# A change to a kernel

A Trainium2 kernel in raw Bass. Each change is traced through the code before it is run; then its result is given, and at the end why.

## The inputs

From the reference program:

~~~python
D_MODEL = 1024
BATCH = 1
SEQ = 1024
DEPTH = 1
DEC_BATCH = 8
DEC_SEQ = 4
PAST_LEN = 2048
PAGE_SIZE = 128
RW_HEADS = 8
RW_HEAD_DIM = 64
RW_WIDTH = RW_HEADS * RW_HEAD_DIM
DECAY_LORA = 64
A_LORA = 64
GATE_LORA = 128
RW_PROJ = 3 * RW_WIDTH + DECAY_LORA + A_LORA + GATE_LORA
RW_SPLITS = (RW_WIDTH, 2 * RW_WIDTH, 3 * RW_WIDTH, 3 * RW_WIDTH + DECAY_LORA, 3 * RW_WIDTH + DECAY_LORA + A_LORA)
LNX_EPS = 64e-5
MLA_HEADS = 8
QK_NOPE = 64
QK_ROPE = 32
V_DIM = 64
Q_LORA = 384
KV_LORA = 256
MLA_WIDTH = MLA_HEADS * V_DIM
MLA_PROJ = Q_LORA + KV_LORA + QK_ROPE
MLA_SCALE = (QK_NOPE + QK_ROPE) ** -0.5
ROPE_THETA = 10000.0
Q_BLOCK = 128
IN_PROJ = MLA_PROJ + RW_PROJ
MIX_WIDTH = RW_WIDTH + MLA_WIDTH
N_MEM = 256
MEM_HEADS = 4
MEM_HEAD_DIM = D_MODEL // MEM_HEADS
MEM_SCALE = MEM_HEAD_DIM ** -0.5
D_FF = 2816
CONV_W = 3
NORM_EPS = 1e-6
kernel_name = 'hymba_rwkv7_mla_memory_convffn_step'
~~~

The reference program's inputs, by name, type and shape:

~~~text
x_prompt: float32 [1, 1024, 1024]
x_sample: float32 [8, 4, 1024]
cache_mla_latent: float32 [1, 160, 128, 256]
cache_mla_krope: float32 [1, 160, 128, 32]
cache_mem_k: float32 [1, 8, 256, 4, 256]
cache_mem_v: float32 [1, 8, 256, 4, 256]
state_rwkv: float32 [1, 8, 8, 64, 64]
state_rwkv_shift: float32 [1, 8, 1792]
state_ffn_conv: float32 [1, 8, 2, 5632]
page_table: int32 [8, 16]
mem_prompt: float32 [1, 256, 1024]
g_mix: float32 [1, 1024]
w_in: float32 [1, 1024, 2464]
q_norm_g: float32 [1, 384]
kv_norm_g: float32 [1, 256]
w_uq: float32 [1, 384, 768]
w_ukv: float32 [1, 256, 1024]
g_mla_out: float32 [1, 512]
rw_mu: float32 [1, 1792]
rw_w0: float32 [1, 512]
rw_w2: float32 [1, 64, 512]
rw_a0: float32 [1, 512]
rw_a2: float32 [1, 64, 512]
rw_g2: float32 [1, 128, 512]
rw_k_k: float32 [1, 512]
rw_k_a: float32 [1, 512]
rw_r_k: float32 [1, 8, 64]
rw_lnx_g: float32 [1, 512]
rw_lnx_b: float32 [1, 512]
w_o: float32 [1, 1024, 1024]
g_mem_q: float32 [1, 1024]
g_mem_kv: float32 [1, 1024]
w_mq: float32 [1, 1024, 1024]
w_mk: float32 [1, 1024, 1024]
w_mv: float32 [1, 1024, 1024]
w_mo: float32 [1, 1024, 1024]
g_ffn: float32 [1, 1024]
w_up: float32 [1, 1024, 5632]
conv_w: float32 [1, 3, 5632]
conv_b: float32 [1, 5632]
w_down: float32 [1, 2816, 1024]
g_final: float32 [1024]
~~~

## The kernel

This version passes the check below. Parts that the changes do not touch are left out, as marked.

~~~python
from contextlib import ExitStack
import numpy as np
import concourse.bass as bass
from concourse import mybir
F32 = mybir.dt.float32
FR = mybir.dt.float32r
I32 = mybir.dt.int32
ALU = mybir.AluOpType
ACT = mybir.ActivationFunctionType
AX = mybir.AxisListType.X
P = 128
D = 1024
TP, NB, TSEQ = 1024, 8, 4
TS = NB * TSEQ
T = TP + TS
C3 = T // 3
DK = D // P
NH, HD = 8, 64
NOPE, ROPE = 64, 32
QL, KVL = 384, 256
QK, KK = QL // P, KVL // P
MLA_PROJ = QL + KVL + ROPE
RWP = 3 * 512 + 64 + 64 + 128
RWK = RWP // P
# ... lines 25 to 31 left out
FK = FF // P
# ... lines 33 to 36 left out
MSCALE = MD ** -0.5
NEG = -1e30
VEC = {}
# ... lines 40 to 43 left out
    VEC[_name] = _n
# ... lines 45 to 53 left out
RWM = 3 * P
# ... lines 55 to 74 left out
    rw = np.zeros((P, 2 * RWM), np.float32)
# ... lines 76 to 81 left out
    half = ROPE // 2
    inv = (np.float32(1) / (np.float32(10000.0) ** (np.arange(half, dtype=np.float32) / np.float32(half)))).astype(np.float32)
# ... lines 84 to 95 left out
    def __init__(self, eng, sem, base=0):
        self.eng, self.sem, self.n, self.base = eng, sem, 0, base
# ... lines 98 to 102 left out
    def __init__(self, nc, ctx, io):
        self.nc, self.ctx, self.io = nc, ctx, io
        self.sems = []
        self.psum = ctx.enter_context(nc.psum_tensor("psum", [P, 8 * 512], F32))
        self.bank = [self.psum[:, i * 512:(i + 1) * 512] for i in range(8)]
    def sb(self, ctx, name, shape, dt=F32):
        return ctx.enter_context(self.nc.sbuf_tensor(name, shape, dt))
    def at(self, base, name, shape, dt=F32, words=0):
        return self.nc.alloc_sbuf_tensor_at(name, shape, dt, offset=base + 4 * words)
    def sem(self, name):
        self.sems.append(self.nc.alloc_semaphore(name=name))
        return self.sems[-1]
# ... lines 115 to 127 left out
    def vec(self, name, k, p0=0, p1=P):
        c = VEC[name] + k
        return self.vecs[p0:p1, c:c + 1]
    def mask(self, name, w=P, rows=P):
        return self.masks[0:rows, MK[name]:MK[name] + w]
def third(ap, n):
    return ap[:, n * C3:(n + 1) * C3]
def rms_stage(k, name, src, nk, gain, dst, eps_d, T_=T, cols=(C3, 3)):
    nc = k.nc
    cw, cn = cols
    sq_done, sum_done, rt_done, rc_done, sq_free = [k.sem(f"{name}_{s}") for s in ("sq", "sum", "rt", "rc", "sqfree")]
    with ExitStack() as ctx:
        sq = k.sb(ctx, f"{name}_sq", [P, 2, T_])
# ... lines 141 to 172 left out
def memory_keys_stage(k, name, w, nk, n_m, rhs, epilogue, engine="vector", cols=(C3, 3), m_of=None, after=None, ahead=2):
# ... lines 174 to 176 left out
    made, taken = k.sem(f"{name}_made"), k.sem(f"{name}_taken")
    wv = w.rearrange("(k p) m -> p k m", p=P)
    m_of = m_of or (lambda m: m)
    with ExitStack() as ctx:
        slot = k.sb(ctx, f"{name}_slot", [P, 2, nk, P])
        with nc.Block() as block:
# ... lines 183 to 186 left out
                def step(m, j):
                    sp.wait_ge(made, cn * (m - 1))
                    sp.dma_start(slot[:, j], wv[:, :, bass.ds(m_of(m) * P, P)]).then_inc(w_in[j], 16)
# ... lines 190 to 197 left out
                def step(i, m, j):
                    pe.wait_ge(w_in[j], 16 * (i + 1))
                    pe.wait_ge(taken, m + 1)
                    for n in range(cn):
                        for kk in range(nk):
                            mm = pe.matmul(k.bank[3 * j + n][:, 0:cw], slot[:, j, kk, :], rhs(kk, n),
                                           start=(kk == 0), stop=(kk == nk - 1))
                        if n < cn - 1:
                            mm.then_inc(made, 1)
                    mm.then_inc(made, 1)
# ... lines 208 to 212 left out
            def take(eng):
                eng.sem_inc(taken, 2)
                def step(m, j):
                    for n in range(cn):
                        eng.wait_ge(made, cn * m + n + 1)
                        last = epilogue(eng, m, j, n, k.bank[3 * j + n][:, 0:cw])
                    last.then_inc(taken, 1)
# ... lines 220 to 230 left out
class Norm:
    def __init__(self, k, name, src, gain, H, L, full, sq, acc, plain=(), src_wait=None, bank=5):
        self.bank = k.bank[bank:bank + 3]
        self.k, self.src, self.gain, self.H, self.L, self.full, self.sq, self.acc = k, src, gain, H, L, full, sq, acc
        self.plain, self.src_wait, self.n = plain, src_wait, len(src)
        self.S = {x: k.sem(f"{name}_{x}") for x in ("sq", "added", "sums", "root", "inv", "full", "high", "low",
                                                    "plain_high", "plain_low")}
    def act(self, act):
        k, S = self.k, self.S
# ... lines 240 to 247 left out
        for n in range(3):
            act.wait_ge(S["sums"], n + 1)
            act.activation(third(self.acc, n), self.bank[n][:, 0:C3], ACT.Sqrt, bias=k.mask("eps", 1),
                           scale=1.0 / (self.n * P)).then_inc(S["root"], 1)
# ... lines 252 to 257 left out
    def pe(self, pe):
        k, S = self.k, self.S
        pe.wait_ge(S["added"], self.n - 1)
        for n in range(3):
            pe.matmul(self.bank[n][:, 0:C3], k.mask("ones"), third(self.acc, n), start=True, stop=True).then_inc(S["sums"], 1)
    def wait_parts(self, pe, n):
        if self.plain:
            pe.wait_ge(self.S["plain_low"], len(self.plain))
        pe.wait_ge(self.S["low"], self.n * (n + 1))
    def dve(self, dve):
        k, S, o = self.k, self.S, len(self.plain)
# ... lines 269 to 275 left out
            dve.tensor_tensor(self.acc, a, self.sq[:, i % 2, :], ALU.add).then_inc(S["added"], 1)
# ... lines 277 to 279 left out
        def low(j):
# ... lines 281 to 295 left out
class RowScale:
    def __init__(self, k, name):
        self.k, self.S = k, {x: k.sem(f"{name}_{x}") for x in ("sums", "root", "inv")}
    def pe(self, pe):
        for n in range(3):
            pe.matmul(self.k.bank[5 + n][:, 0:C3], self.k.mask("ones"), third(self.k.acc, n), start=True, stop=True)\
              .then_inc(self.S["sums"], 1)
    def act(self, act):
        for n in range(3):
            act.wait_ge(self.S["sums"], n + 1)
            act.activation(third(self.k.acc, n), self.k.bank[5 + n][:, 0:C3], ACT.Sqrt, bias=self.k.mask("eps", 1),
                           scale=1.0 / D).then_inc(self.S["root"], 1)
    def dve(self, dve):
        for n in range(3):
            dve.wait_ge(self.S["root"], n + 1)
            dve.reciprocal(third(self.k.acc, n), third(self.k.acc, n)).then_inc(self.S["inv"], 1)
        dve.wait_ge(self.S["inv"], 3)
class NextInput:
    def __init__(self, k, name, gain, H, L, sq):
        self.k, self.gain, self.H, self.L, self.sq = k, gain, H, L, sq
        self.S = {x: k.sem(f"{name}_{x}") for x in ("high", "squared", "low", "added")}
    def act(self, act, m):
        x = self.k.x[:, bass.ds(m, 1), :]
        act.activation(self.H[:, bass.ds(m, 1), :], x, ACT.Copy, scale=self.k.vecs[:, bass.ds(VEC[self.gain] + m, 1)])\
           .then_inc(self.S["high"], 1)
        act.activation(self.sq[:, :].unsqueeze(1), x, ACT.Square).then_inc(self.S["squared"], 1)
    def start(self, dve):
        dve.memset(self.k.acc[:, :], 0.0).then_inc(self.S["added"], 1)
    def dve(self, dve, m):
        x = self.k.x[:, bass.ds(m, 1), :]
        dve.wait_ge(self.S["high"], m + 1)
        dve.scalar_tensor_tensor(self.L[:, bass.ds(m, 1), :], x, self.k.vecs[:, bass.ds(VEC[self.gain] + m, 1)],
                                 self.H[:, bass.ds(m, 1), :].bitcast(F32), ALU.mult, ALU.subtract).then_inc(self.S["low"], 1)
# ... lines 329 to 340 stand in the diff
    w_high, w_low, made, taken = [k.sem(f"{name}_{s}") for s in ("w_high", "w_low", "made", "taken")]
    def pairs(eng, lo, step):
        with eng.Fori(lo // 2, n_m // 2) as i:
            for j in range(2):
                step(i, 2 * i + j, j)
        if n_m % 2:
            step(n_m // 2, n_m - 1, 0)
    with ExitStack() as ctx:
        slot = k.sb(ctx, f"{name}_slot", [P, 2, DK * P])
        part = k.sb(ctx, f"{name}_part", [P, 2, 2, DK * P], FR)
        with nc.Block() as block:
            @block.sync
            def _(sp):
                for dst, src, sem in first:
                    sp.dma_start(dst, src).then_inc(sem, 16)
                for j in range(2):
                    sp.dma_start(slot[:, j], w[j]).then_inc(w_in[j], 16)
                for dst, src, sem in then:
                    sp.dma_start(dst, src).then_inc(sem, 16)
                def load(i, m, j):
                    sp.wait_ge(w_low, m - 1)
                    sp.dma_start(slot[:, j], w[bass.ds(m, 1)].rearrange("a p n -> p (a n)")).then_inc(w_in[j], 16)
                pairs(sp, 2, load)
            @block.gpsimd
            def _(pool):
                def divide(i, m, j, free=True):
# ... lines 367 to 369 left out
                    pool.tensor_tensor(part[:, j, 0], slot[:, j], k.mask("ones", 1).broadcast_to([P, D]), ALU.mult).then_inc(w_high, 1)
                    pool.wait_ge(w_high, m + 1)
                    pool.tensor_tensor(part[:, j, 1], slot[:, j], part[:, j, 0].bitcast(F32), ALU.subtract).then_inc(w_low, 1)
                divide(0, 0, 0, False)
                divide(0, 1, 1, False)
# ... lines 375 to 399 stand in the diff
                for count, ep in groups:
                    def step(m, j):
                        for n in range(3):
                            eng.wait_ge(made, 3 * (m0 + m) + n + 1)
                            last = ep(eng, m, n, k.bank[3 * j + n][:, 0:C3])
                        last.then_inc(taken, 1)
                        if nxt:
                            nxt.dve(eng, m)
                    if count > 1:
                        with eng.Fori(0, count // 2) as i:
                            for a in range(2):
                                step(2 * i + a, (m0 + a) % 2)
                    if count % 2:
                        step(count - 1, (m0 + count - 1) % 2)
# ... lines 414 to 421 stand in the diff
                    rows.act(act)
                if nxt:
                    def following(i, m, j):
                        act.wait_ge(taken, m + 3)
                        nxt.act(act, m)
# ... lines 427 to 434 stand in the diff
                    rows.dve(dve)
                if nxt:
                    nxt.start(dve)
                drain(dve)
                if after:
                    after(dve, made)
def load_stage(k):
    nc, io = k.nc, k.io
    s_load = k.sem("s_load")
    with nc.Block() as block:
        @block.sync
        def _(sp):
            sp.dma_start(k.masks[:, :], io["masks"]).then_inc(s_load, 16)
            sp.dma_start(k.vecs[:, :], io["vecs"]).then_inc(s_load, 16)
            sp.wait_ge(s_load, 32)
def scaled(k, dst):
    def ep(eng, m, n, ps):
        return eng.tensor_tensor(dst[:, bass.ds(m, 1), n * C3:(n + 1) * C3], ps.unsqueeze(1),
                                 third(k.acc, n).unsqueeze(1), ALU.mult)
# ... lines 454 to 460 stand in the diff
    def rope_key(dve, made):
        dve.memset(k.rw[:, :, T:TR], 0.0).then_inc(s_zero, 1)
        dve.wait_ge(s_rot, 16)
        own = Chain(dve, s_kr)
        for n in range(3):
            dve.wait_ge(made, 3 * n_main + n + 1)
            c, ps = slice(n * C3, (n + 1) * C3), k.bank[3 * (n_main % 2) + n]
            own(dve.tensor_tensor(k.krope[64:96, c], ps[64:96, 0:C3], k.rot[64:96, 0, c], ALU.mult))
            own(dve.tensor_tensor(u[64:96, c], ps[96:128, 0:C3], k.rot[96:128, 1, c], ALU.mult))
            own(dve.tensor_tensor(k.krope[64:96, c], k.krope[64:96, c], u[64:96, c], ALU.add))
            own(dve.tensor_tensor(k.krope[64:96, c], k.krope[64:96, c], k.acc[64:96, c], ALU.mult))
    sq = k.rw[:, 0:2, 0:T]
# ... lines 473 to 503 stand in the diff
GSUM = [sum(GROUPS[:i + 1]) for i in range(TILES)]
NG = GSUM[-1]
def mla_prompt_stage(k, cq_low, qabs, qrope):
    nc, io = k.nc, k.io
    S = {n: k.sem(f"mp_{n}") for n in (
        "w_high", "w_low", "q_made", "k_made", "v_made", "ukt_made", "qabs_made", "q_taken", "qr_cos", "qr_sin", "qr_taken",
        "k_taken", "v_taken", "ukt_taken", "qabs_taken", "s_made", "maxed", "m_ready", "e_done", "r_done",
        "t_made", "t_taken", "o_made", "o_taken", "ot_made", "ot_taken", "kr_there", "out")}
    w_in = [k.sem(f"mp_w{j}") for j in range(2)]
    cq, lat = k.cqkv[:, 0:QK, :], k.cqkv[:, QK:QK + KK, :]
    B, QH, UKV = k.bank, NOPE + ROPE, 2 * HD
    with ExitStack() as ctx:
# ... lines 516 to 531 left out
        with nc.Block() as block:
# ... lines 533 to 556 left out
                    pool.tensor_tensor(uqp[:, j, 0], uq[:, j], k.mask("ones", 1).broadcast_to([P, QK * P]), ALU.mult)\
# ... lines 558 to 726 left out
            def _(dve):
# ... lines 728 to 739 left out
                def piece(h, j, p):
# ... lines 741 to 752 left out
                    elif p == 7:
                        dve.wait_ge(S["qabs_made"], h + 1)
                        for kk in range(KK):
                            last = dve.tensor_copy(
# ... lines 757 to 790 left out
def mla_sample_stage(k, free_y, free_cq, qabs, qrope):
    nc, io = k.nc, k.io
# ... lines 793 to 795 left out
    S = {n: k.sem(f"ms_{n}") for n in (
        "pg", "w", "kr0", "q_there", "t_made", "t_taken", "s_made", "s_copied", "s_taken", "n_made", "n_masked", "new_taken",
        "maxed", "m_ready", "e_done", "r_done", "pt_made", "pt_taken", "x_made", "x_taken", "o_made", "o_taken", "ot_made", "ot_taken", "uv_made")}
    LOADED = (0, 1, 3, 4, 6), (2, 5, 7)
    k_in = [[[k.sem(f"ms_k{e}{j}{g}") for g in range(NGP)] for j in range(2)] for e in "sp"]
    loads = [[2 * sum(n % 8 in mine for n in range(GP * g, GP * (g + 1))) for g in range(NGP)] for mine in LOADED]
    B = k.bank
    lat = k.cqkv[:, QK:QK + KK, :]
# ... lines 804 to 810 stand in the diff
        qb = k.sb(ctx, "ms_qb", [P, 2, KK, R])
        qrb = k.sb(ctx, "ms_qrb", [ROPE, 2, R])
        krn = k.sb(ctx, "ms_krn", [ROPE, 2, TSEQ])
        newT = k.sb(ctx, "ms_newT", [P, 2, KK, TSEQ])
        new = k.sb(ctx, "ms_new", [TSEQ, KVL])
# ... lines 816 to 831 left out
        def load_keys(eng, e):
            eng.wait_ge(S["pg"], 16)
# ... lines 834 to 843 left out
            with eng.Fori(1, NB // 2) as i:
                for j in range(2):
                    eng.wait_ge(S["o_made"], 2 * i + j - 1)
                    load(2 * i + j, j)
        with nc.Block() as block:
# ... lines 849 to 855 stand in the diff
            @block.gpsimd
            def _(pool):
                load_keys(pool, 1)
# ... lines 859 to 905 left out
                def step(b, j, before):
                    transposes(b, j, 0)
                    if before:
                        scores(b - 1, 1 - j, NGP - 1)
                        new_tokens(b - 1, 1 - j)
                    transposes(b, j, 1)
                    scores(b, j, 0)
                    if before:
                        probabilities(b - 1, 1 - j)
                    transposes(b, j, 2)
                    if before:
                        outputs(b - 1, 1 - j)
                    scores(b, j, 1)
                    if before:
                        turn_outputs(b - 1)
                    transposes(b, j, 3)
                    scores(b, j, 2)
# ... lines 923 to 939 left out
            def _(act):
# ... lines 941 to 956 left out
                def copy_outputs(b):
                    act.wait_ge(S["ot_made"], b + 1)
                    for kk in range(KK):
                        last = act.activation(olT[:, kk, :, bass.ds(b, 1), :],
                                              o_tr[:, kk * R:(kk + 1) * R].rearrange("p (h t) -> p h t", h=NH), ACT.Copy)
                    last.then_inc(S["ot_taken"], 1)
                def step(b, j, before):
                    act.activation(qb[:, j, :, :], qabs[:, :, bass.ds(b, 1), :, :].rearrange("p k b h t -> p k (b h t)"),
                                   ACT.Copy).then_inc(S["q_there"], 1)
                    act.activation(qrb[:, j, :], qrope[:, bass.ds(b, 1), :, :].rearrange("p b h t -> p (b h t)"),
                                   ACT.Copy).then_inc(S["q_there"], 1)
                    act.activation(krn[:, j, :], kr0[:, bass.ds(b * TSEQ, TSEQ)], ACT.Copy).then_inc(S["q_there"], 1)
                    act.activation(newT[:, j, :, :], lat[:, :, bass.ds(TP + b * TSEQ, TSEQ)], ACT.Copy)\
                       .then_inc(S["q_there"], 1)
                    copy_keys(b, j, 0)
                    copy_keys(b, j, 1)
                    if before:
                        exponential(b - 1, 1 - j)
                        copy_probabilities(b - 1)
                    copy_keys(b, j, 2)
                    if before:
                        copy_outputs(b - 1)
                    copy_keys(b, j, 3)
# ... lines 980 to 982 left out
                    copy_outputs(b)
                batches(act, step, tail)
# ... lines 985 to 990 stand in the diff
                    dve.reduce_max(gmax[:, g:g + 1], B[5][0:R, :], AX).then_inc(S["s_taken"], 1)
                def maximum(b, j):
                    dve.wait_ge(S["n_made"], b + 1)
                    dve.tensor_tensor(sc[:, j, PAST:], new_sc, k.mask("new_causal", TSEQ, R), ALU.add).then_inc(S["n_masked"], 1)
# ... lines 995 to 1002 left out
                def divide(b, j):
                    dve.wait_ge(S["e_done"], b + 1)
                    dve.reciprocal(stat[:, 3:4], stat[:, 2:3]).then_inc(S["r_done"], 1)
# ... lines 1006 to 1013 left out
                def step(b, j, before):
                    if before:
                        scores(b - 1, 1 - j, NGP - 1)
                        maximum(b - 1, 1 - j)
                        divide(b - 1, 1 - j)
                    scores(b, j, 0)
                    if before:
# ... lines 1021 to 1027 stand in the diff
                    divide(b, j)
                    new_probabilities(b)
                    take_outputs(b)
                batches(dve, step, tail)
                dve.wait_ge(S["uv_made"], 1)
                for j in range(2):
                    dve.tensor_copy(k.mla[j * HD:(j + 1) * HD, :, TP:T],
                                    B[j][j * HD:(j + 1) * HD, 0:4 * TS].rearrange("p (h n) -> p h n", h=4))
def rwkv_prep_stage(k, c, a, kk, keep):
# ... lines 1037 to 1072 stand in the diff
                        if i >= 2:
                            pe.wait_ge(S["z_taken"], i - 1)
                        pe.matmul(B[i % 2][:, 0:C3], w2[0:64, q * P:(q + 1) * P], third(rw[0:64, 12, 0:T], n),
                                  start=True, stop=True).then_inc(S["z_made"], 1)
                        if i >= 2:
# ... lines 1078 to 1083 stand in the diff
                        mm = pe.matmul(B[4 + n][32 * q:32 * q + 32, 0:C3], k.mask("pick", 32), third(tmp[:, q % 2, :], n),
                                       start=True, stop=True)
                    mm.then_inc(S["ss_made"], 1)
                for q in range(G):
                    for n in range(3):
                        i = 3 * q + n
                        pe.wait_ge(S["inv"], 3)
                        if i >= 4:
                            pe.wait_ge(S["bc_taken"], i - 3)
                        pe.matmul(B[i % 4][:, 0:C3], k.masks[32 * q:32 * q + 32, MK["spread"]:MK["spread"] + P],
# ... lines 1094 to 1100 stand in the diff
                for q in range(G):
                    for n in range(3):
                        i = 3 * q + n
                        act.wait_ge(S["z_made"], i + 1)
                        act.activation(c[:, q, 1 + n * C3:1 + (n + 1) * C3], B[i % 2][:, 0:C3], ACT.Tanh,
                                       bias=hb[:, q:q + 1], scale=0.5).then_inc(S["z_taken"], 1)
# ... lines 1107 to 1112 stand in the diff
                        act.wait_ge(S["ss_made"], q - 1)
                    act.activation(tmp[:, q % 2, :], kk[:, q, 0:T], ACT.Square).then_inc(S["sq"], 1)
                act.wait_ge(S["ss_made"], G)
                for n in range(3):
                    act.activation(tmp[:, 0, n * C3:(n + 1) * C3], B[4 + n][:, 0:C3], ACT.Sqrt).then_inc(S["root"], 1)
# ... lines 1118 to 1139 stand in the diff
                w = -0.5 * float(np.exp(-0.5))
                for q in range(G):
                    dve.wait_ge(S["z_taken"], 3 * (q + 1))
                    dve.wait_ge(S["a_taken"], 3 * (q + 1))
                    own(dve.tensor_scalar(c[:, q, 1:1 + T], c[:, q, 1:1 + T], w, w, ALU.mult, ALU.add))
                    own(dve.tensor_tensor_scan(c[:, q, 1:1 + TR], keep[:, :], c[:, q, 1:1 + TR], 0.0, ALU.mult, ALU.add))
                    own(dve.tensor_scalar(a[:, q, 0:T], a[:, q, 0:T], 0.5, 0.5, ALU.mult, ALU.add))
                for n in range(3):
                    t = tmp[:, 0, n * C3:(n + 1) * C3]
                    dve.wait_ge(S["root"], n + 1)
# ... lines 1150 to 1155 stand in the diff
                        dve.wait_ge(S["bc_made"], 3 * q + n + 1)
                        dve.tensor_tensor(x, x, B[(3 * q + n) % 4][:, 0:C3], ALU.mult).then_inc(S["bc_taken"], 1)
                    t, kq, aq = tmp[:, 1, :], rw[:, 4 + q, 0:T], a[:, q, 0:T]
                    own(dve.tensor_scalar(t, aq, k.vec("rw_k_a", q), k.vec("rw_k_a", q), ALU.mult, ALU.subtract))
                    own(dve.scalar_tensor_tensor(kq, t, 1.0, kq, ALU.add, ALU.mult))
                    dve.wait_ge(S["bc_taken"], 3 * (q + 1))
                    own(dve.tensor_tensor(aq, aq, kk[:, q, 0:T], ALU.mult))
LEVELS = 6
def rwkv_chunk_stage(k, c, b, kk, keep, free_b, free_kk):
    nc, io, rw = k.nc, k.io, k.rw
    B = k.bank
    S = {n: k.sem(f"rc_{n}") for n in (
        "masks", "zero", "prev", "exp", "bd", "a_made", "vt_made", "a_taken", "l_taken", "vt_taken",
        "kkt_taken", "lev_made", "n_taken", "t_taken", "mv_made", "mv_taken", "wt_made", "wt_taken", "sa_made", "sa_taken",
        "o_made", "o_taken", "st_made", "s1", "s_ready", "out",
        "ut_made", "ut_taken", "sb_zero", "sx_made", "sx_taken", "ex", "ns_made", "sum", "ns_done")}
# ... lines 1172 to 1175 left out
    with ExitStack() as ctx:
# ... lines 1177 to 1189 left out
        def pe_common(pe, c_, sl):
            KR, BK = KR_[:, sl], BK_[:, sl]
# ... lines 1192 to 1283 left out
        def scaled(dve, c_, sl, n):
            tok = bass.ds(c_ * CH, CH)
            KR, BK, ex = KR_[:, sl], BK_[:, sl], ex_[:, sl]
            for hh in range(2):
                h, o = slice(hh * CH, (hh + 1) * CH), slice(hh * CH, (hh + 1) * CH)
                if n == 0:
                    ins = dve.tensor_copy(BK[h, :, 2, o], rw[h, 8:12, tok])
# ... lines 1291 to 1330 left out
        with nc.Block() as block:
# ... lines 1332 to 1345 left out
            def _(pe):
                pe.wait_ge(S["zero"], 3)
                def chunk(c_, sl):
                    KR = KR_[:, sl]
# ... lines 1350 to 1416 left out
        G = NCH
# ... lines 1418 to 1510 left out
def rwkv_out_stage(k, y):
    nc, io, rw = k.nc, k.io, k.rw
    B = k.bank
    S = {n: k.sem(f"ro_{n}") for n in ("w", "sig", "gated", "mean", "c_done", "sq", "var", "root", "inv", "rk", "made",
                                       "own", "aff")}
    Y = lambda q, n=None: y[:, q, 1:1 + T] if n is None else y[:, q, 1 + n * C3:1 + (n + 1) * C3]
    G = 4
    with ExitStack() as ctx:
        g2 = k.sb(ctx, "ro_g2", [P, 512])
        sq = k.sb(ctx, "ro_sq", [P, 2, T])
        inv = k.sb(ctx, "ro_inv", [P, T])
# ... lines 1522 to 1602 left out
                        dve.tensor_tensor(Y(q, n), Y(q, n), B[j + 2][:, 0:C3], ALU.mult).then_inc(S["own"], 1)
def residual(k):
    def ep(eng, m, n, ps):
        xs = k.x[:, bass.ds(m, 1), n * C3:(n + 1) * C3].rearrange("p a t -> p (a t)")
        return eng.tensor_tensor(xs, xs, ps, ALU.add)
    return ep
def memory_kv_stage(k, kmT, vm, wv):
    nc, io = k.nc, k.io
    S = {n: k.sem(f"mk_{n}") for n in ("in", "w", "v_made", "v_taken", "out")}
# ... lines 1612 to 1646 left out
    nc, io = k.nc, k.io
    B = k.bank
# ... lines 1649 to 1651 left out
    S = {n: k.sem(f"ma_{n}") for n in names + ("q_there",)}
# ... lines 1653 to 1751 left out
                def step(i, j, next1, next2, next3):
                    turned(i, 0)
                    act.wait_ge(Z["m_ready"], i + 1)
                    act.activation(zpr[:, :], z_s, ACT.Exp, bias=zst[:, 1:2], scale=MSCALE, accum_out=zst[:, 2:3])\
                       .then_inc(Z["e_done"], 1)
                    if next1:
                        exponentials(i + 1, 1 - j)
                    act.wait_ge(Z["t_made"], i + 1)
                    act.activation(zpT[:, :, :].rearrange("p a n -> p (a n)"), z_t, ACT.Copy).then_inc(Z["t_taken"], 1)
                    turned(i, 1)
                    if next3:
                        queries(i + 3, 1 - j)
# ... lines 1764 to 1789 left out
                def step(i, j, next1, next2, next3):
                    dve.wait_ge(Z["s_made"], i + 1)
                    dve.reduce_max(zst[:, 0:1], z_s, AX).then_inc(Z["maxed"], 1)
                    dve.wait_ge(Z["maxed"], i + 1)
                    dve.tensor_scalar(zst[:, 1:2], zst[:, 0:1], -MSCALE, None, ALU.mult).then_inc(Z["m_ready"], 1)
                    if next1:
                        maxima(i + 1, 1 - j)
                    dve.wait_ge(Z["e_done"], i + 1)
                    dve.reciprocal(zst[:, 3:4], zst[:, 2:3]).then_inc(Z["r_done"], 1)
                    dve.wait_ge(Z["r_done"], i + 1)
                    dve.tensor_scalar(zpr[:, :], zpr[:, :], zst[:, 3:4], None, ALU.mult).then_inc(Z["p_scaled"], 1)
                    if next1:
                        divide(i + 1, 1 - j)
                    cols = bass.ds(i * P, P)
                    put(slice(0, 4), cols, B[6].rearrange("p (c n) -> p c n", c=4), S, 2 * i)
                    put(slice(0, DK), bass.ds(TP + i * TSEQ, TSEQ), z_o.rearrange("p (c n) -> p c n", c=DK), Z, i)
                    put(slice(4, DK), cols, B[7].rearrange("p (c n) -> p c n", c=4), S, 2 * i + 1)
# ... lines 1807 to 1809 left out
def ffn_stage(k, H, L, hid, hid_full):
    nc, io = k.nc, k.io
    B = k.bank
# ... lines 1813 to 1816 left out
    S = {n: k.sem(f"ff_{n}") for n in (
        "past_in", "zero", "w_high", "w_low", "up_made", "up_taken", "past", "u_free", "c_first", "c_mid", "c_done", "cap", "tanh",
        "g_done", "hid_full", "hid_high", "hid_low", "down_made", "down_taken",
        "squared", "added", "out")}
    rows = RowScale(k, "nffn")
    w_in = [k.sem(f"ff_w{j}") for j in range(2)]
    DG = 3 * DK
    with ExitStack() as ctx:
# ... lines 1825 to 1834 left out
        with nc.Block() as block:
# ... lines 1836 to 1861 left out
                    pool.tensor_tensor(dst[:, 0], slot[:, j], k.mask("ones", 1).broadcast_to([P, D]), ALU.mult).then_inc(S["w_high"], 1)
# ... lines 1863 to 1943 left out
            def _(dve):
# ... lines 1945 to 1951 left out
                def rows_of(i, q, j):
                    t, w = 2 * i + j, TP - 2 * C3
                    for n in range(3):
                        ps, f = B[(3 * (2 * q + j) + n) % 4], third(k.acc, n)
                        dve.wait_ge(S["up_made"], 3 * t + n + 1)
                        if n < 2:
                            last = dve.tensor_tensor(u[:, j, 2 + n * C3:2 + (n + 1) * C3], ps[:, 0:C3], f, ALU.mult)
                        else:
                            dve.tensor_tensor(u[:, j, 2 + 2 * C3:UP], ps[:, 0:w], f[:, 0:w], ALU.mult)
                            by_batch = lambda ap: ap[:, w:C3].rearrange("p (b n) -> p b n", b=NB)
                            last = dve.tensor_tensor(seg(u[:, j, :], 2), by_batch(ps), by_batch(f), ALU.mult)
                        last.then_inc(S["up_taken"], 1)
                def convolve(i, j):
                    t = 2 * i + j
                    dve.wait_ge(S["c_first"], t + 1)
                    dst = cap[:, bass.ds(i + FK * j, 1), :, :].rearrange("p a s j -> p (a s) j")
# ... lines 1968 to 1979 left out
                def multiply(i, q, buf):
# ... lines 1981 to 1983 left out
                    high, low, full = hid[:, buf, 0, q, :], hid[:, buf, 1, q, :], hid_full[:, buf, 1, q, :]
# ... lines 1985 to 2005 left out
                        dve.tensor_tensor(k.acc, k.acc, cv_[:, m % 2, 0:T], ALU.add).then_inc(S["added"], 1)
                    else:
                        dve.tensor_copy(k.acc, cv_[:, 0, 0:T]).then_inc(S["added"], 1)
# ... lines 2009 to 2027 left out
def final_stage(k, y):
    s, s_full = k.sem("y_out"), k.sem("y_full")
    rows = RowScale(k, "nfin")
# ... lines 2031 to 2046 left out
def program(nc, io):
    with ExitStack() as ctx:
        k = K(nc, ctx, io)
        k.masks = k.sb(ctx, "masks", [P, NMK])
        k.vecs = k.sb(ctx, "vecs", [P, NVEC])
        k.acc = k.sb(ctx, "acc", [P, T])[:, :]
# ... lines 2053 to 2057 left out
        k.rw = k.at(wide, "rw", [P, RWK, TR])
        H, L = k.at(wide, "high", [P, DK, T], FR), k.at(wide, "low", [P, DK, T], FR, words=DK * T)
        full = k.at(wide, "full", [P, DK, T], words=DK * T)
        k.y, k.mla = k.at(mix, "y", [P, 4, 1 + TR]), k.at(mix, "mla", [P, 4, T], words=Y_WORDS)
# ... lines 2062 to 2087 left out
        k.debug("rw", k.y[:, :, 1:1 + T])
        k.x = k.sb(ctx, "x", [P, DK, T])
        s_x = k.sem("x1")
        with ExitStack() as actx:
            spare = start()
# ... lines 2093 to 2103 stand in the diff
            place = lambda name, shape, words: k.at(wide, name, shape, words=DK * T + words)
            kmT, vm = place("kmT", [P, DK, NM], 0), place("vm", [P, 2, D], DK * NM)
            memory_kv_stage(k, kmT, vm, k.at(wide, "mk_wv", [P, DK, D]))
            q = k.at(wide, "q", [P, DK, T])
            linear_stage(k, "mq", io["w_mq"], DK, [(DK, scaled(k, q))], m_high, m_low, rows=RowScale(k, "nmq"))
            memory_attention_stage(k, q, kmT, vm, m_high, m_low, place("ma_q", [P, 2, DK, P], 2 * DK * NM),
                                   place("ma_p", [P, 2, MH, NM], 2 * DK * NM + 2 * D))
            with ExitStack() as octx:
                sq = k.sb(octx, "nffn_tile", [P, T])
                linear_stage(k, "mo", io["w_mo"], DK, [(DK, residual(k))], m_high, m_low,
                             nxt=NextInput(k, "to_ffn", "g_ffn", H, L, sq[:, :]))
# ... lines 2115 to 2127 left out
    io = {}
    for name, a in arrays.items():
        io[name] = nc.dram_tensor(f"in_{name}", a.shape, mybir.dt.from_np(a.dtype), kind="ExternalInput").ap()
    for name, shape in OUTS.items():
        io[name] = nc.dram_tensor(name, shape, F32, kind="ExternalOutput").ap()
# ... lines 2133 to 2135 left out
def kernel(**inputs):
# ... lines 2137 to 2141 left out
    m, rw, rot, keep, batch = tables()
    arrays = {"masks": m, "rwmasks": rw, "rot": rot, "keep": keep, "batchmask": batch}
    arrays["vecs"] = tile(_np.concatenate([x[n].reshape(-1, P) for n in VEC]).T)
# ... lines 2145 to 2152 left out
    arrays["shift0"] = tile(x["state_rwkv_shift"][0].reshape(NB, RWK, P).transpose(2, 1, 0))
# ... lines 2154 to 2160 left out
    key, half = w[:, QL + KVL:MLA_PROJ], ROPE // 2
# ... lines 2162 to 2172 left out
    T_ = lambda a: tile(a.T)
# ... lines 2174 to 2183 left out
~~~

## The check

Each version is built for the chip and then run in the instruction-level simulator with its race detector on. The run must end, and the outputs must be finite and agree with the reference within bounds. A version can fail by a data race, a semaphore race, a deadlock, NaN or inf, wrong values, a read of memory that it has not written, or a refusal by the build. The simulator fills memory that was never written with NaN and refuses most reads of bytes that still belong to an earlier tile. The race detector takes semaphore waits and drains, with what follows from them, as order. Queue order serves between TensorE's matmuls and transposes, except in the row-tile case below; on another engine it does not order a compute instruction's write after an earlier compute instruction's read, whatever the distance. It also counts as data races, when nothing orders them, two engines on one PSUM bank and 32-partition quadrant, reads included; two matmuls from different row tiles of one tiling mode into one bank and quadrant; and two Pool instructions in which different Q7 cores both read or both write the same 16 partitions, the cores being counted from each operand's start partition. A wait on an engine's compute instruction covers its earlier compute instructions. Most reads of SBUF or PSUM bytes last written under another tensor's name are refused, padding included.

## Change 1, to the kernel above

~~~diff
--- before.py
+++ after.py
@@ -329,12 +329,33 @@
         dve.wait_ge(self.S["squared"], m + 1)
         dve.wait_ge(self.S["added"], m + 1)
         dve.tensor_tensor(self.k.acc, self.k.acc, self.sq, ALU.add).then_inc(self.S["added"], 1)
+class TwoParts:
+    def __init__(self, k, name, src, H, L):
+        self.k, self.src, self.H, self.L = k, src, H, L
+        self.S = {x: k.sem(f"{name}_{x}") for x in ("high", "low")}
+    def act(self, act):
+        for n in range(3):
+            for i, (x, g) in enumerate(self.src):
+                act.activation(third(self.H[:, i, :], n), third(x, n), ACT.Copy, scale=1.0 if g is None else g)\
+                   .then_inc(self.S["high"], 1)
+    def dve(self, dve):
+        for n in range(3):
+            for i, (x, g) in enumerate(self.src):
+                dve.wait_ge(self.S["high"], len(self.src) * n + i + 1)
+                dst, x, high = third(self.L[:, i, :], n), third(x, n), third(self.H[:, i, :], n).bitcast(F32)
+                if g is None:
+                    ins = dve.tensor_tensor(dst, x, high, ALU.subtract)
+                else:
+                    ins = dve.scalar_tensor_tensor(dst, x, g, high, ALU.mult, ALU.subtract)
+                ins.then_inc(self.S["low"], 1)
+    def wait_parts(self, pe, n):
+        pe.wait_ge(self.S["low"], len(self.src) * (n + 1))
 def products(pe, ps, w, rhs, nk, inc):
     for kk in range(nk):
         for n, (a, b) in enumerate(((0, 0), (0, 1), (1, 0))):
             mm = pe.matmul(ps, w(a, kk), rhs(b, kk), start=(kk == 0 and n == 0), stop=(kk == nk - 1 and n == 2))
     mm.then_inc(inc, 1)
-def linear_stage(k, name, w, n_m, groups, H, L, norm=None, rows=None, prepare=None, nxt=None, first=(), then=(), after=None,
+def linear_stage(k, name, w, n_m, groups, H, L, rows=None, prepare=None, nxt=None, first=(), then=(), after=None,
                  drain_wait=None):
     nc = k.nc
     w_in = [k.sem(f"{name}_w{j}") for j in range(2)]
@@ -375,25 +396,25 @@
                 pairs(pool, 2, divide)
             @block.tensor
             def _(pe):
-                if norm:
-                    norm.pe(pe)
-                if prepare:
-                    prepare.wait_parts(pe)
-                if rows:
-                    rows.pe(pe)
                 def step(i, m, j):
                     pe.wait_ge(w_low, m + 1)
                     pe.wait_ge(taken, m + 1)
                     for n in range(3):
-                        if norm:
-                            norm.wait_parts(pe, n)
-                        if rows and n == 2:
+                        if prepare and isinstance(m, int) and m == 0:
+                            prepare.wait_parts(pe, n)
+                        if rows and n == 2 and not (isinstance(m, int) and m == 0):
                             pe.wait_ge(rows.S["root"], 3)
                         products(pe, k.bank[3 * j + n][:, 0:C3], lambda a, kk: part[:, j, a, kk * P:(kk + 1) * P],
                                  lambda b, kk: third((H, L)[b][:, kk, :], n), DK, made)
-                pairs(pe, 0, step)
+                if rows and not prepare:
+                    rows.pe(pe)
+                step(0, 0, 0)
+                if rows and prepare:
+                    prepare.wait_squares(pe)
+                    rows.pe(pe)
+                step(0, 1, 1)
+                pairs(pe, 2, step)
             def drain(eng):
-                eng.sem_inc(taken, 2)
                 if drain_wait:
                     eng.wait_ge(*drain_wait)
                 m0 = 0
@@ -414,8 +435,6 @@
                     m0 += count
             @block.scalar
             def _(act):
-                if norm:
-                    norm.act(act)
                 if prepare:
                     prepare.act(act)
                 if rows:
@@ -427,8 +446,7 @@
                     pairs(act, 0, following)
             @block.vector
             def _(dve):
-                if norm:
-                    norm.dve(dve)
+                dve.sem_inc(taken, 2)
                 if prepare:
                     prepare.dve(dve)
                 if rows:
@@ -454,7 +472,7 @@
     return ep
 def proj_stage(k, H, L, x):
     nc, io = k.nc, k.io
-    s_x = [k.sem(f"x0_{i}") for i in range(4)]
+    s_x = [k.sem(f"x0_{i}") for i in range(3)]
     s_rot, s_zero, s_kr = [k.sem(f"kr_{x}") for x in ("rot", "zero", "own")]
     xv = io["x"].rearrange("(k p) t -> p k t", p=P)
     n_main = QK + KK + RWK
@@ -473,31 +491,35 @@
     class Prepare:
         S = {n: k.sem(f"x0_{n}") for n in ("high", "squared", "added", "low")}
         def act(self, act):
-            for i in range(DK):
-                act.wait_ge(s_x[i // 2], 16)
-                act.activation(H[:, i, :], x[:, i, :], ACT.Copy, scale=k.vec("g_mix", i)).then_inc(self.S["high"], 1)
-                if i >= 2:
-                    act.wait_ge(self.S["added"], max(1, i - 2))
-                act.activation(sq[:, i % 2, :], x[:, i, :], ACT.Square).then_inc(self.S["squared"], 1)
+            for n in range(3):
+                act.wait_ge(s_x[n], 16)
+                for i in range(DK):
+                    act.activation(third(H[:, i, :], n), third(x[:, i, :], n), ACT.Copy, scale=k.vec("g_mix", i))\
+                       .then_inc(self.S["high"], 1)
+                    if i >= 2:
+                        act.wait_ge(self.S["added"], (DK - 1) * n + max(1, i - 2))
+                    act.activation(third(sq[:, i % 2, :], n), third(x[:, i, :], n), ACT.Square).then_inc(self.S["squared"], 1)
         def dve(self, dve):
-            for i in range(DK):
-                dve.wait_ge(self.S["high"], i + 1)
-                dve.wait_ge(self.S["squared"], i + 1)
-                dve.scalar_tensor_tensor(L[:, i, :], x[:, i, :], k.vec("g_mix", i), H[:, i, :].bitcast(F32),
-                                         ALU.mult, ALU.subtract).then_inc(self.S["low"], 1)
-                if i >= 1:
-                    if i >= 2:
-                        dve.wait_ge(self.S["added"], i - 1)
-                    dve.tensor_tensor(k.acc, sq[:, 0, :] if i == 1 else k.acc, sq[:, i % 2, :], ALU.add)\
-                       .then_inc(self.S["added"], 1)
-        def wait_parts(self, pe):
-            pe.wait_ge(self.S["low"], DK)
-            pe.wait_ge(self.S["added"], DK - 1)
+            for n in range(3):
+                for i in range(DK):
+                    dve.wait_ge(self.S["squared"], DK * n + i + 1)
+                    dve.wait_ge(self.S["high"], DK * n + i + 1)
+                    dve.scalar_tensor_tensor(third(L[:, i, :], n), third(x[:, i, :], n), k.vec("g_mix", i),
+                                             third(H[:, i, :], n).bitcast(F32), ALU.mult, ALU.subtract).then_inc(self.S["low"], 1)
+                    if i >= 1:
+                        if i >= 2:
+                            dve.wait_ge(self.S["added"], (DK - 1) * n + i - 1)
+                        dve.tensor_tensor(third(k.acc, n), third(sq[:, 0, :] if i == 1 else k.acc, n), third(sq[:, i % 2, :], n),
+                                          ALU.add).then_inc(self.S["added"], 1)
+        def wait_parts(self, pe, n):
+            pe.wait_ge(self.S["low"], DK * (n + 1))
+        def wait_squares(self, pe):
+            pe.wait_ge(self.S["added"], 3 * (DK - 1))
     with ExitStack() as ctx:
         u = k.sb(ctx, "x0_u", [P, T])
         linear_stage(k, "pj", io["w_in"], QK + KK + RWK + 1, [(QK + KK, scaled(k, k.cqkv)), (RWK, scaled(k, k.rw))], H, L,
                      prepare=Prepare(), rows=RowScale(k, "nmix"),
-                     first=[(x[:, 2 * i:2 * i + 2, :], xv[:, 2 * i:2 * i + 2, :], s_x[i]) for i in range(4)],
+                     first=[(x[:, :, n * C3:(n + 1) * C3], xv[:, :, n * C3:(n + 1) * C3], s_x[n]) for n in range(3)],
                      then=[(k.rot[:, :, :].rearrange("p a t -> p (a t)"), io["rot"], s_rot)], after=rope_key)
 TILES = TP // P
 GROUPS = [(i + 4) // 4 for i in range(TILES)]
@@ -804,7 +826,12 @@
     sc = k.at(free_y, "ms_sc", [R, 2, PAST + TSEQ])
     kT = k.at(free_cq, "ms_kT", [P, 2, KK, GC])
     krT = k.at(free_cq, "ms_krT", [ROPE, 2, GC], words=2 * KK * GC)
+    rw = k.rw
+    X = {n: k.sem(f"sh_{n}") for n in ("in", "last", "diff", "first", "shifted", "out")}
     with ExitStack() as ctx:
+        sh0 = k.sb(ctx, "sh_0", [P, RWK, NB])
+        last = k.sb(ctx, "sh_last", [P, RWK, 1 + NB])
+        tmp = k.sb(ctx, "sh_tmp", [P, 2, T])
         pages = k.sb(ctx, "ms_pages", [1, NB * NPG], I32)
         keys = k.sb(ctx, "ms_keys", [P, 2, NPG, LW])
         kr0 = k.sb(ctx, "ms_kr0", [ROPE, TS])
@@ -849,7 +876,11 @@
             @block.sync
             def _(sp):
                 sp.dma_start(pages[:, :], io["pages"]).then_inc(S["pg"], 16)
+                sp.dma_start(sh0[:, :, :], io["shift0"]).then_inc(X["in"], 16)
                 load_keys(sp, 0)
+                sp.wait_ge(X["last"], 2)
+                sp.dma_start(io["o_shift"], last[:, :, :]).then_inc(X["out"], 16)
+                sp.wait_ge(X["out"], 16)
                 for kk in range(KK):
                     sp.dma_start(wuv[:, kk, :, :], io["w_ukv"].rearrange("h p (k m) -> p k h m", k=KK)[:, kk, :, HD:])\
                       .then_inc(S["w"], 16)
@@ -985,6 +1016,19 @@
             @block.vector
             def _(dve):
                 dve.sem_inc(S["s_taken"], 1)
+                dve.tensor_copy(last[:, :, 0:1], rw[:, :, TP - 1:TP]).then_inc(X["last"], 1)
+                dve.tensor_copy(last[:, :, 1:], rw[:, :, TP + TSEQ - 1:T:TSEQ]).then_inc(X["last"], 1)
+                dve.wait_ge(X["last"], 2)
+                dve.wait_ge(X["in"], 16)
+                def shift(m, j):
+                    p, t, one = rw[:, bass.ds(m, 1), :], tmp[:, j, :].unsqueeze(1), bass.ds(m, 1)
+                    dve.tensor_tensor(t[:, :, 1:T], p[:, :, 0:T - 1], p[:, :, 1:T], ALU.subtract).then_inc(X["diff"], 1)
+                    dve.tensor_scalar(t[:, :, 0:1], p[:, :, 0:1], -1.0, None, ALU.mult)
+                    dve.wait_ge(X["diff"], m + 1)
+                    dve.tensor_tensor(t[:, :, TP:T:TSEQ], sh0[:, one, :], p[:, :, TP:T:TSEQ], ALU.subtract).then_inc(X["first"], 1)
+                    dve.wait_ge(X["first"], m + 1)
+                    dve.scalar_tensor_tensor(p[:, :, 0:T], t[:, :, 0:T], k.vecs[:, bass.ds(VEC["rw_mu"] + m, 1)], p[:, :, 0:T],
+                                             ALU.mult, ALU.add).then_inc(X["shifted"], 1)
                 def scores(b, j, g):
                     dve.wait_ge(S["s_made"], NGP * b + g + 1)
                     dve.tensor_copy(sc[:, j, g * GC:(g + 1) * GC], B[5][0:R, :]).then_inc(S["s_copied"], 1)
@@ -1021,7 +1065,12 @@
                         new_probabilities(b - 1)
                         take_outputs(b - 1)
                     scores(b, j, 1)
+                    more = not (isinstance(b, int) and b == NB - 1)
+                    if more:
+                        shift(2 * b, 0)
                     scores(b, j, 2)
+                    if more:
+                        shift(2 * b + 1, 1)
                 def tail(b, j):
                     scores(b, j, NGP - 1)
                     maximum(b, j)
@@ -1037,36 +1086,39 @@
     nc, io, rw = k.nc, k.io, k.rw
     B = k.bank
     S = {n: k.sem(f"rp_{n}") for n in (
-        "in", "w", "own", "zero", "last", "shifted", "half", "tanh", "z_made", "z_taken", "a_made", "a_taken", "kk", "sq", "ss_made",
-        "root", "inv", "bc_made", "bc_taken", "out")}
+        "in", "w", "own", "zero", "half", "tanh", "z_made", "z_taken", "a_made", "a_taken", "kk", "sq", "ss_made",
+        "root", "inv", "bc_made", "bc_taken",
+        "m_squared", "m_added", "m_sums", "m_root", "m_inv")}
     G = 4
     with ExitStack() as ctx:
-        sh0 = k.sb(ctx, "rp_sh0", [P, RWK, NB])
-        last = k.sb(ctx, "rp_last", [P, RWK, 1 + NB])
+        msq = k.sb(ctx, "rp_msq", [P, 2, T])
         tmp = k.sb(ctx, "rp_tmp", [P, 2, T])
         w2 = k.sb(ctx, "rp_w2", [P, 512])
         hb = k.sb(ctx, "rp_hb", [P, 2 * G])
         with nc.Block() as block:
             @block.sync
             def _(sp):
-                sp.dma_start(sh0[:, :, :], io["shift0"]).then_inc(S["in"], 16)
                 sp.dma_start(keep[:, :], io["keep"]).then_inc(S["in"], 16)
                 sp.dma_start(w2[0:64, :], io["rw_w2"]).then_inc(S["w"], 16)
                 sp.dma_start(w2[64:128, :], io["rw_a2"]).then_inc(S["w"], 16)
-                sp.wait_ge(S["last"], 2)
-                sp.dma_start(io["o_shift"], last[:, :, :]).then_inc(S["out"], 16)
-                sp.wait_ge(S["out"], 16)
             @block.gpsimd
             def _(pool):
                 pool.memset(c[:, :, 0:1], 0.0).then_inc(S["zero"], 1)
                 pool.memset(c[:, :, 1 + T:], 0.0).then_inc(S["zero"], 1)
                 pool.memset(a[:, :, T:], 0.0).then_inc(S["zero"], 1)
                 pool.memset(kk[:, :, T:], 0.0).then_inc(S["zero"], 1)
+                for i in range(1, 4):
+                    pool.wait_ge(S["m_squared"], i + 1)
+                    if i >= 2:
+                        pool.wait_ge(S["m_added"], i - 1)
+                    pool.tensor_tensor(k.acc, msq[:, 0, :] if i == 1 else k.acc, msq[:, i % 2, :], ALU.add).then_inc(S["m_added"], 1)
+                pool.wait_ge(S["m_inv"], 3)
+                for i in range(4):
+                    pool.tensor_tensor(k.mla[:, i, :], k.mla[:, i, :], k.acc, ALU.mult)
             @block.tensor
             def _(pe):
                 pe.wait_ge(S["w"], 32)
                 pe.wait_ge(S["tanh"], 1)
-                pe.wait_ge(S["shifted"], RWK)
                 for q in range(G):
                     for n in range(3):
                         i = 3 * q + n
@@ -1078,6 +1130,11 @@
                             pe.wait_ge(S["a_taken"], i - 1)
                         pe.matmul(B[2 + i % 2][:, 0:C3], w2[64:128, q * P:(q + 1) * P], third(rw[64:128, 12, 0:T], n),
                                   start=True, stop=True).then_inc(S["a_made"], 1)
+                pe.wait_ge(S["m_added"], 3)
+                for n in range(3):
+                    if n:
+                        pe.wait_ge(S["m_root"], n)
+                    pe.matmul(B[7][:, 0:C3], k.mask("ones"), third(k.acc, n), start=True, stop=True).then_inc(S["m_sums"], 1)
                 for q in range(G):
                     pe.wait_ge(S["sq"], q + 1)
                     for n in range(3):
@@ -1094,7 +1151,6 @@
                                   third(tmp[32 * q:32 * q + 32, 0, :], n), start=True, stop=True).then_inc(S["bc_made"], 1)
             @block.scalar
             def _(act):
-                act.wait_ge(S["shifted"], 13)
                 act.activation(rw[0:64, 12, 0:T], rw[0:64, 12, 0:T], ACT.Tanh).then_inc(S["tanh"], 1)
                 act.wait_ge(S["half"], 1)
                 act.wait_ge(S["zero"], 4)
@@ -1107,6 +1163,14 @@
                         act.wait_ge(S["a_made"], i + 1)
                         act.activation(a[:, q, n * C3:(n + 1) * C3], B[2 + i % 2][:, 0:C3], ACT.Tanh,
                                        bias=hb[:, G + q:G + q + 1], scale=0.5).then_inc(S["a_taken"], 1)
+                for i in range(4):
+                    if i >= 2:
+                        act.wait_ge(S["m_added"], max(1, i - 2))
+                    act.activation(msq[:, i % 2, :], k.mla[:, i, :], ACT.Square).then_inc(S["m_squared"], 1)
+                for n in range(3):
+                    act.wait_ge(S["m_sums"], n + 1)
+                    act.activation(third(k.acc, n), B[7][:, 0:C3], ACT.Sqrt, bias=k.mask("eps", 1), scale=1.0 / 512)\
+                       .then_inc(S["m_root"], 1)
                 for q in range(G):
                     act.wait_ge(S["kk"], q + 1)
                     if q >= 2:
@@ -1118,22 +1182,10 @@
             @block.vector
             def _(dve):
                 own = Chain(dve, S["own"])
-                dve.wait_ge(S["in"], 32)
-                dve.tensor_copy(last[:, :, 0:1], rw[:, :, TP - 1:TP]).then_inc(S["last"], 1)
-                dve.tensor_copy(last[:, :, 1:], rw[:, :, TP + TSEQ - 1:T:TSEQ]).then_inc(S["last"], 1)
-                dve.wait_ge(S["last"], 2)
-                order = [12] + [m for m in range(RWK) if m != 12]
-                for n, m in enumerate(order):
-                    p, t = rw[:, m, :], tmp[:, n % 2, :]
-                    own(dve.tensor_tensor(t[:, 1:T], p[:, 0:T - 1], p[:, 1:T], ALU.subtract))
-                    dve.tensor_scalar(t[:, 0:1], p[:, 0:1], -1.0, None, ALU.mult)
-                    own(dve.tensor_tensor(t[:, TP:T:TSEQ], sh0[:, m, :], p[:, TP:T:TSEQ], ALU.subtract))
-                    dve.scalar_tensor_tensor(p[:, 0:T], t[:, 0:T], k.vec("rw_mu", m), p[:, 0:T], ALU.mult, ALU.add)\
-                       .then_inc(S["shifted"], 13 if n == 0 else 1)
+                dve.wait_ge(S["in"], 16)
                 own(dve.tensor_scalar(hb[:, 0:G], k.vecs[:, VEC["rw_w0"]:VEC["rw_w0"] + G], 0.5, None, ALU.mult))
                 dve.tensor_scalar(hb[:, G:], k.vecs[:, VEC["rw_a0"]:VEC["rw_a0"] + G], 0.5, None, ALU.mult)\
                    .then_inc(S["half"], 1)
-                dve.wait_ge(S["shifted"], 12 + RWK)
                 for q in range(G):
                     dve.tensor_scalar(kk[:, q, 0:T], rw[:, 4 + q, 0:T], k.vec("rw_k_k", q), None, ALU.mult)\
                        .then_inc(S["kk"], 1)
@@ -1150,6 +1202,9 @@
                     own(dve.tensor_scalar(t, t, 1e-12, None, ALU.max))
                     dve.reciprocal(t, t).then_inc(S["inv"], 1)
                 dve.wait_ge(S["inv"], 3)
+                for n in range(3):
+                    dve.wait_ge(S["m_root"], n + 1)
+                    dve.reciprocal(third(k.acc, n), third(k.acc, n)).then_inc(S["m_inv"], 1)
                 for q in range(G):
                     for n in range(3):
                         x = third(kk[:, q, 0:T], n)
@@ -2093,11 +2148,11 @@
             k.sb(actx, "spare_area", [P, DK * T])
             m_high, m_low = k.at(mix, "m_high", [P, DK, T], FR), k.at(spare, "m_low", [P, DK, T], FR)
             with ExitStack() as octx:
-                sq = k.sb(octx, "nmla_tile", [P, 2, T])
-                norm = Norm(k, "nmla", [k.mla[:, i, :] for i in range(4)], "g_mla_out", H, L, full, sq[:, :, :], k.acc,
-                            plain=[(i, k.y[:, i, 1:1 + T]) for i in range(4)])
-                linear_stage(k, "wo", io["w_o"], DK, [(DK, residual(k))], H, L, norm=norm, drain_wait=(s_x, 16),
-                             nxt=NextInput(k, "to_mq", "g_mem_q", m_high, m_low, sq[:, 0, :]),
+                sq = k.sb(octx, "wo_tile", [P, T])
+                parts = TwoParts(k, "wo_in", [(k.y[:, i, 1:1 + T], None) for i in range(4)]
+                                 + [(k.mla[:, i, :], k.vec("g_mla_out", i)) for i in range(4)], H, L)
+                linear_stage(k, "wo", io["w_o"], DK, [(DK, residual(k))], H, L, prepare=parts, drain_wait=(s_x, 16),
+                             nxt=NextInput(k, "to_mq", "g_mem_q", m_high, m_low, sq[:, :]),
                              then=[(k.x[:, :, :], io["x"].rearrange("(k p) t -> p k t", p=P), s_x)])
             k.debug("x1", k.x[:, :, :])
             k.recycle()
~~~

### Trace

1. Hunks, in order.
 - `TwoParts`: new class; semaphores `high` and `low`; writes H and L by thirds.
 - `linear_stage`: `norm` is gone; PE steps 0 and 1 are peeled; `rows.pe` moves (banks 5 to 7); `sem_inc(taken, 2)` moves to the head of the DVE queue.
 - `proj_stage`: x arrives in three column thirds; `Prepare` runs by thirds over `sq`, `k.acc`, H and L.
 - `mla_sample_stage`: takes over the token shift; new `sh0`, `last`, `tmp`, semaphores `X`, and in-place writes of `rw`.
 - `rwkv_prep_stage`: the shift is removed; the MLA row norm is added on ACT, Pool, PE (bank 7) and DVE, with `msq` and `k.acc`.
 - `program`: `wo` uses `TwoParts`; the `sq` tile shrinks.

2. `taken`. Only `drain(dve)` is called, so the single `dve.sem_inc(taken, 2)` keeps the count. PE m=0 needs 1, m=1 needs 2, and m=2 needs 3, which is the first `last.then_inc(taken, 1)`. ACT waits for `m + 3`, so for m=0 also 3. DVE now increments before its preparation, but the count of 2 only frees untouched banks.

3. Could PE hang with `rows.pe` behind step 0? For `pj`, m=0 needs `w_low` 1, `taken` 1 and `low` 8, 16, 24. None depends on `rows`. DVE sits in `rows.dve` waiting for `root`, which needs the sums, which need `added` 21; PE reaches that after step 0. The cycle does not exist.

4. Bank 5. `rows.pe` writes banks 5, 6, 7. Step m=1 uses banks 3, 4, 5, and its n=2 waits `rows.S["root"]` for 3, so ACT has read bank 5. Step m=0 uses bank 2, so skipping that wait harms nothing. In `mq`, `rows.pe` still comes first. `n_m` for `pj` is 3+2+14+1 = 20, so `pairs(pe, 2, step)` runs i = 1..9, m = 2..19.

5. `Prepare` counts. Each third makes 8 `high`, 8 `squared`, 8 `low` and 7 `added`. ACT at n=1, i=2 waits `added` 7+1 = 8, the add that read both slots of this third. At i=4 it waits 9, the add of i=2, which read slot 0. At n=2, i=7 it waits 14+5 = 19, the add of i=5, which read slot 1. For i=0 and 1 the third's columns are untouched so far. DVE at i waits `added` 7n+i-1, its previous accumulation. The final value is 21, equal to `3 * (DK - 1)`. DMA thirds have a semaphore each, so `wait_ge(s_x[n], 16)` means landed.

6. Does PE read H complete? `low` 8(n+1) comes from DVE, which had waited `high` 8n+i+1; so H and L of third n are both finished. Steps from m=1 follow the n=2 wait of step 0.

7. `rw` rows 0 and 1 hold `sq` and are later overwritten by `scaled(k, k.rw)` on DVE. DVE's `wait_ge(self.S["inv"], 3)` covers its earlier reads, and `squared` covers ACT's writes.

8. `wo`. Counts: `high` is waited for as 8n+i+1, in ACT's issue order; `low` is 8(n+1). Index order is y in 0..3 and mla in 4..7, matching the old `plain` placement. `m_high` lies in `mix` over y and mla: can `nxt.act` overwrite them early? It waits `taken` ≥ 3, a DVE increment issued after all 24 subtractions, each after its `high`; both engines' reads are covered. `k.acc` is only cleared by `nxt.start`. `TwoParts` lacks `wait_squares`, but `rows` is None here.

9. Shift in the sample stage, m=0. A writes t[1:T] and increments `diff`; B writes t[0]. The wait for `diff` 1 orders C's overwrite of columns 1024, 1028, ... after A. The wait for `first` 1 covers C and, being later, B; then D reads t and rewrites p in place. D's write also follows the reads of p in A, B and C.

10. Nobody waits on `shifted`: is tmp reused too early? Shift m=2 writes slot 0, which D of m=0 read. Between them, shift m=1 waits `diff` 2, and A of m=1 was issued after D of m=0, so that wait covers the read. For slot 1, shift m=2's `diff` 3 wait covers D of m=1. A middle trip b=3 (m=6, 7) repeats this.

11. `last` copies read rw before the shift; `wait_ge(X["last"], 2)` orders D's writes behind them. SP exports `last` after the same count; those increments stand at DVE's head, so the later `wuv` loads are only delayed. `sh0` is guarded by `X["in"]` 16. Names: nested `last =` assignments printed are local to their own functions, and the printed DVE and SP bodies assign none.

12. Range: m must stop at 13. b=0..6 gives 0..13; b=7 must be skipped, which happens if `batches` passes it as a Python int. `batches` is left out, so this remains unseen; the guard's form fits a peeled last batch.

13. Is the shift before its consumers? `program`'s calls are left out. `ms_sc` lies at `free_y`, which fits a sample stage before y is filled. `keep` alone now increments `in`, hence 16. Removed `shifted` waits guarded only work now in an earlier block.

14. MLA norm. Pool i=1 waits `m_squared` 2 and reads both slots; ACT i=2 and i=3 wait `m_added` 1. Pool i=2 waits 3 squares and `m_added` 1; i=3 waits 4 and 2. PE waits `m_added` 3, then reuses bank 7 after `m_root` n, so ACT has read it. Other banks in this stage are 0..6. ACT writes third n of acc after `m_sums` n+1. DVE inverts after `m_root`, and Pool multiplies after `m_inv` 3; ACT's reads of mla precede `m_root`. Pool operands are all SBUF at partition 0, so core shares match. The scale 1/512 equals the old 1/(4·128).

15. Queue order for a hang. ACT: tanh loop, squares, m-roots, then kk squares. PE: z/a loop, m-sums, ss sums. DVE: m-inverse after `inv`, before the `bc_taken` multiplies. PE's bc needs only `inv` 3 and earlier `bc_taken`. No loop closes.

16. Space: the sample stage gains 448+504+8448 = 9400 bytes per partition; prep nets +7496. The totals cannot be formed from the printed lines.

17. No fault is found in printed lines. The riskiest access is the reuse of `tmp[:, j]`, closed by the next shift's `dve.wait_ge(X["diff"], m + 1)`. Residual doubt lies in `batches` and in space. The forecast is a pass.

Verdict before the run: it passes the check (chance of passing: 80 in 100).

### Result

The version passed the check.

## Why change 1 passed

A near version deadlocked:

~~~text
DeadlockException: Deadlock detected!
simulate(): machine quiescent with 12 timeline(s) still parked — deadlock:
  Core 0: PE waits for DVE, DVE waits for ACT, ACT waits for PE.
  The program has branches, so an instruction said to be still to come may never run.
  Core 0: PE is stuck at I-156 (EventSemaphore, just before kernel.py:356): pj_taken (Sem119) is 0 and must be >= 1. DVE I-670 (EventSemaphore, just after kernel.py:311) would add 2, but comes 3 instructions after I-664, where DVE is stuck; 5 more instructions would add to it.
[cut]
~~~

From that version to this one:

~~~diff
--- before.py
+++ after.py
@@ -416,5 +416,4 @@
                 pairs(pe, 2, step)
             def drain(eng):
-                eng.sem_inc(taken, 2)
                 if drain_wait:
                     eng.wait_ge(*drain_wait)
@@ -448,4 +447,5 @@
             @block.vector
             def _(dve):
+                dve.sem_inc(taken, 2)
                 if prepare:
                     prepare.dve(dve)
~~~

PE now runs `step(0, 0, 0)` before `rows.pe(pe)`, so its first `pe.wait_ge(taken, m + 1)`, value 1, must be met before any row sums exist.

`dve.sem_inc(taken, 2)` at the head of the DVE block supplies it. Step 0 then needs only `w_low` and the parts, PE reaches `rows.pe(pe)`, ACT makes the roots and DVE passes `rows.dve(dve)`.

In the near version the increment opened `drain`, behind `prepare.dve(dve)` and `rows.dve(dve)`. DVE waited there for `root`, ACT waited for `sums`, and PE waited for `taken`. The message shows this ring: `pj_taken` is 0, and DVE I-670, which would add 2, comes 3 instructions after I-664, where DVE is stuck. That I-664 is the wait on `root` is likely; the message does not name its semaphore.

In the original kernel `rows.pe(pe)` preceded every step, which made the late increment harmless.

The early credit of 2 does not expose bank 5 either: step m=1, n=2 waits `rows.S["root"]` for 3.

The deciding rule, from the code and the message, is that an engine's queue reaches an increment only after every wait ahead of it.

On a chip. No chip run of this version is shown, and a pass in the simulator leaves that open.

The trace in hindsight. The forecast was right. Step 3 decided it: step 0's waits do not depend on the row sums. It took `taken` 1 for granted there, and step 2 noted that the increment now precedes the preparation; neither said that the old place would close a ring.

Step 2 is false in "only frees untouched banks": the second credit admits m=1, whose bank 5 `rows.pe` has written. Step 4 gives the line that protects it.

Step 12 rested on the left-out `batches`, step 13 on left-out calls, and step 8's "matching the old `plain` placement" on left-out lines of `Norm`. The pass settles the doubts about `batches`, the order of the stages and space for this build.

To carry over. When a change lets one engine do work before a phase that it used to do first, check that the initial credit its wait needs is issued on the other queue ahead of every wait that depends on that phase.
